# A change to a kernel

A Trainium2 kernel in Tile for eight cores. Each change is traced through the code before it is run; then its result is given, and at the end why.

## The inputs

From the reference program:

~~~python
D_MODEL = 1024
BATCH = 1
SEQ = 1024
DEPTH = 1
CTX_LEN = 256
GRID_W = 64
D_CONV = 1024
CONV_W = 3
N_HEADS = 8
DK = 64
DV = 128
D_MLSTM = N_HEADS * DV
D_FF = 4 * D_MODEL
CHUNK = 128
N_DIR = 2
N_BRANCH = 2
EPS = 1e-6
STATE_SPLITS = (N_HEADS * DK, D_MLSTM, N_DIR * N_HEADS, N_DIR * N_HEADS)
REST_SPLITS = (N_HEADS * DK, D_MLSTM, D_CONV, D_CONV, D_CONV, N_BRANCH * D_MODEL)
COL_SPLITS = STATE_SPLITS + REST_SPLITS
D_IN = sum(COL_SPLITS)
N_STATE_COLS = sum(STATE_SPLITS)
COL_OFFSETS = tuple(np.cumsum(COL_SPLITS)[:-1].tolist())
STATE_OFFSETS = tuple(np.cumsum(STATE_SPLITS)[:-1].tolist())
F_GATE_OFFSET = N_HEADS * DK + D_MLSTM + N_DIR * N_HEADS
kernel_name = "hybrid_conv_mlstm_prefix_dit"
_drawn_inputs = setup_float32
def setup_float32(seed: int = 0) -> dict:
    key = jax.random.key(0)
    ks = jax.random.split(key, 20)
    def nrm(k, shape, s):
        return jax.random.normal(k, shape, jnp.float32) * s
    b_in = nrm(ks[7], (DEPTH, D_IN), 0.02)
    b_in = b_in.at[:, F_GATE_OFFSET:F_GATE_OFFSET + N_DIR * N_HEADS].add(
        jnp.tile(jnp.linspace(3.0, 6.0, N_HEADS), N_DIR))
    return {
        "x": nrm(ks[0], (BATCH, SEQ, D_MODEL), 1.0),
        "c": nrm(ks[1], (BATCH, D_MODEL), 1.0),
        "ctx": nrm(ks[2], (BATCH, CTX_LEN, D_MODEL), 1.0),
        "c_ctx": nrm(ks[3], (D_MODEL,), 1.0),
        "w_mod": nrm(ks[4], (DEPTH, D_MODEL, 6 * D_MODEL), 0.5 * D_MODEL ** -0.5),
        "b_mod": nrm(ks[5], (DEPTH, 6 * D_MODEL), 0.02),
        "norm1_w": 1.0 + nrm(ks[6], (DEPTH, D_MODEL), 0.02),
        "w_in": nrm(ks[8], (DEPTH, D_MODEL, D_IN), D_MODEL ** -0.5),
        "b_in": b_in,
        "conv_w": nrm(ks[9], (DEPTH, CONV_W, D_CONV), 0.5),
        "mlstm_norm_w": 1.0 + nrm(ks[10], (DEPTH, D_MLSTM), 0.02),
        "w_conv_out": nrm(ks[11], (DEPTH, D_CONV, D_MODEL), D_CONV ** -0.5),
        "w_mlstm_out": nrm(ks[12], (DEPTH, D_MLSTM, D_MODEL), D_MLSTM ** -0.5),
        "w_out": nrm(ks[13], (DEPTH, D_MODEL, D_MODEL), D_MODEL ** -0.5),
        "norm2_w": 1.0 + nrm(ks[14], (DEPTH, D_MODEL), 0.02),
        "w_ff1": nrm(ks[15], (DEPTH, D_MODEL, D_FF), D_MODEL ** -0.5),
        "w_ff2": nrm(ks[16], (DEPTH, D_FF, D_MODEL), D_FF ** -0.5),
        "final_norm_w": 1.0 + nrm(ks[17], (D_MODEL,), 0.02),
    }
def setup_float32(seed=0):
    import zlib
    import numpy as np
    out = dict(_drawn_inputs(seed))
    spreads = {}
    factors = {'ctx': 24.792,
     'c_ctx': 27.344,
     'norm1_w': 6.798,
     'mlstm_norm_w': 64.0,
     'norm2_w': 48.784,
     'final_norm_w': 8.045,
     'w_mlstm_out': 3.082}
    for name, (base, spread) in spreads.items():
        noise = np.random.default_rng([zlib.crc32(name.encode()), seed]).standard_normal(out[name].shape)
        drawn = base * np.exp(spread * noise) if base else spread * noise
        out[name] = __import__('jax').numpy.asarray(drawn.astype(out[name].dtype))
    for name, factor in factors.items():
        out[name] = (out[name] * factor).astype(out[name].dtype)
    return out
def setup_inputs():
    return {k: jnp.asarray(v).astype(jnp.bfloat16) for k, v in setup_float32(0).items()}
~~~

## The kernel

This version passes the check below. Parts that the changes do not touch are left out, as marked.

~~~python
from contextlib import ExitStack
from concourse import bass, mybir
from concourse.libnrt import PhysicalAddress, get_dma_mask_from_physical, logical_to_physical_core_id
from concourse.kernels.custom_comms.mesh import tile_mesh_allgather_device, tile_mesh_alltoall_device
F32 = mybir.dt.float32
BF16 = mybir.dt.bfloat16
ACT = mybir.ActivationFunctionType
ALU = mybir.AluOpType
P = 128
T = 1024
D = 1024
KD = 8
# ... lines 13 to 19 stand in the diff
        "conv_w": (None, None, EIGHT),
        "mlstm_norm_w": (None, EIGHT),
    }
def rev(ap):
    return ap[:, ::-1]
def kernel(tc, ins, outs):
    nc = tc.nc
    out = outs[0]
    x, c, ctx, c_ctx = ins["x"][0], ins["c"][:, :], ins["ctx"][0], ins["c_ctx"][:]
    w_mod, b_mod = ins["w_mod"][0], ins["b_mod"][:, :]
    w_in, b_in = ins["w_in"][0], ins["b_in"][:, :]
    pid = nc.partition_id()
    with ExitStack() as es:
# ... lines 33 to 36 left out
        pool = lambda name, bufs=1: es.enter_context(tc.sbuf_pool(name=name, bufs=bufs))
        cst = pool("cst")
        big = pool("big")
        wp = pool("wp", 5)
        rot = pool("rot", 2)
        sm = pool("sm", 2)
        dram = es.enter_context(tc.tile_pool(name="dram", bufs=1, space=bass.MemoryType.DRAM))
        ps_mm = es.enter_context(tc.psum_pool(name="ps_mm", bufs=4))
        ps_tr = es.enter_context(tc.psum_pool(name="ps_tr", bufs=2))
        ps_sm = es.enter_context(tc.psum_pool(name="ps_sm", bufs=2))
        def mmt(shape, dt=F32, name="mm"):
            return ps_mm.tile(shape, dt, name=name, tag="mm")
        def trt(shape, dt=BF16, name="tr"):
            return ps_tr.tile(shape, dt, name=name, tag="tr")
        def smt(shape, dt=F32, name="sm"):
            return ps_sm.tile(shape, dt, name=name, tag="sm")
# ... lines 53 to 71 left out
        wr0 = big.tile([P, KD, 388], BF16, name="wr0", tag="wr0")
        wg = big.tile([P, KD, 32], BF16, name="wg")
        wmrg = big.tile([P, KD, 2, P], BF16, name="wmrg", tag="wmrg")
# ... lines 75 to 77 left out
        load_x(0)
        load_x(1)
        nc.sync.dma_start(out=wr0[:, :, 64:128], in_=wi_v[:, :, bass.ds(pid * 64, 64)])
# ... lines 81 to 100 stand in the diff
                                pattern=[[-1, P]], channel_multiplier=1)
        identb = cst.tile([P, P], BF16, name="identb")
        nc.gpsimd.tensor_copy(out=identb[:], in_=identf[:])
# ... lines 104 to 114 left out
        nc.gpsimd.dma_start(out=vec[0:8, :], in_=ins["norm1_w"][:, :].rearrange("o (k p) -> (o k) p", p=P))
        nc.gpsimd.dma_start(out=vec[8:16, :], in_=ins["norm2_w"][:, :].rearrange("o (k p) -> (o k) p", p=P))
        nc.gpsimd.dma_start(out=vec[16:19, :], in_=ins["conv_w"][0])
        nc.gpsimd.dma_start(out=vec[19:20, :], in_=ins["mlstm_norm_w"][:, :])
        nc.gpsimd.dma_start(out=vec[20:25, :], in_=bi_v[0, 1:6, bass.ds(pid * P, P)])
        nc.gpsimd.dma_start(out=vec[25:29, :], in_=bm_v[0, 2:6, bass.ds(pid * P, P)])
        def rsqrt(dst, ss, n, scale):
            t = sm.tile([P, n], F32, name="rs_t", tag="rs_t")
            nc.gpsimd.tensor_scalar(out=t[:], in0=ss, scalar1=scale, scalar2=EPS, op0=ALU.mult, op1=ALU.add)
            nc.gpsimd.tensor_tensor(out=dst, in0=t[:], in1=halfneg[:, 0:n], op=ALU.pow)
        ps_v = trt([P, 16], BF16, name="ps_v")
# ... lines 126 to 129 left out
        nc.scalar.activation(th[:], ct[:], ACT.Tanh, scale=0.5)
        hv = cst.tile([P, 16], F32, name="hv")
        nc.vector.tensor_scalar(out=hv[:], in0=ct[:], scalar1=0.5, scalar2=None, op0=ALU.mult)
        st = cst.tile([P, 2, KD], BF16, name="st")
        nc.vector.scalar_tensor_tensor(out=st[:].rearrange("p a k -> p (a k)"), in0=th[:], scalar=1.0, in1=hv[:],
                                       op0=ALU.add, op1=ALU.mult)
        ps_m1 = smt([2, 256], name="ps_m1")
        for k in range(KD):
            nc.tensor.matmul(ps_m1[:], lhsT=st[:, :, k], rhs=wmod1[:, k].rearrange("p s d -> p (s d)"),
# ... lines 139 to 143 left out
        tile_mesh_allgather_device(tc, m1r[:], m1s[:], "R a f -> S (R a) f", replica_groups=GROUPS)
        gate_dma = nc.sync.dma_start(out=wg[:], in_=wi_v[:, :, 1536:1568])
        tc.add_manual_dep(gate_dma.ins, m1_last.ins.name, mybir.DependencyInfo(mybir.DependencyClass.Sync, mybir.DependencyReason.DATA))
        nc.sync.dma_start(out=wr0[:, :, 0:64], in_=wi_v[:, :, bass.ds(pid * 64 + 1568, 64)])
        load_x(2)
        load_x(3)
        nc.sync.dma_start(out=wr0[:, :, 260:388], in_=w6[:, :, 0, bass.ds(pid * P, P)])
# ... lines 151 to 154 left out
        for s in range(2):
            nc.sync.dma_start(out=wmrg[:, :, s, :], in_=w6[:, :, 4 + s, bass.ds(pid * P, P)])
        wmod2 = big.tile([P, KD, 4, P], BF16, name="wmod2", tag="wmod2")
        for s in range(4):
            nc.sync.dma_start(out=wmod2[:, :, s, :], in_=wm_v[:, :, 2 + s, bass.ds(pid * P, P)])
        xo = big.tile([P, D], BF16, name="xo")
# ... lines 161 to 167 stand in the diff
        ss = cst.tile([P, 10], F32, name="ss")
        rstd = cst.tile([P, 10], F32, name="rstd")
        def sumsq(i):
            junk = rot.tile([P, D], BF16, name="junk", tag="junk", bufs=1)
            nc.scalar.activation(junk[:], xst[:, i, :], ACT.Square, accum_out=ss[:, i:i + 1])
        def tok_T(i):
            tp = trt([P, KD, P], BF16, name="tp")
            for k in range(KD):
                nc.tensor.transpose(tp[:, k], xst[:, i, k * P:(k + 1) * P], identb[:])
            if i in (5, 8):
                nc.scalar.copy(out=xT[:, :, i * P:(i + 1) * P], in_=tp[:])
# ... lines 179 to 196 left out
        nc.gpsimd.tensor_add(out=negib[:], in0=identf[:, 0:64], in1=identf[:, 64:128])
        nc.gpsimd.tensor_scalar(out=negib[:], in0=negib[:], scalar1=-1.0, scalar2=None, op0=ALU.mult)
# ... lines 199 to 206 left out
        G = cst.tile([P, 2, 2, 32], F32, name="G")
        nc.gpsimd.memset(G[:], 0.0)
        MR = cst.tile([1, 2, 2, 32], F32, name="MR")
# ... lines 210 to 219 stand in the diff
        nc.vector.tensor_copy(out=vt[:], in_=ps_w[:])
        nc.vector.tensor_copy(out=wr0[:, :, 256:260],
                              in_=wg[:].rearrange("p k (g h) -> p k g h", h=8)[:, :, :, bass.ds(pid, 1)].rearrange("p k g h -> p k (g h)"))
        nc.vector.tensor_copy(out=br[:, 256:260],
                              in_=bg[:].rearrange("p (g h) -> p g h", h=8)[:, :, bass.ds(pid, 1)].rearrange("p g h -> p (g h)"))
        nc.vector.tensor_scalar(out=wr0[:, :, 64:128], in0=wr0[:, :, 64:128], scalar1=0.125, scalar2=None, op0=ALU.mult)
        nc.vector.tensor_scalar(out=br[:, 64:128], in0=br[:, 64:128], scalar1=0.125, scalar2=None, op0=ALU.mult)
        ps_mt = smt([P, 2, 16], name="ps_mt")
        for s in range(2):
            nc.tensor.matmul(ps_mt[:, s], lhsT=m1r[:, s * P:(s + 1) * P], rhs=identf[0:16, 0:16], start=True, stop=True)
        modc = cst.tile([P, 2, KD, 2], F32, name="modc")
        nc.vector.tensor_copy(out=modc[:].rearrange("p s k a -> p s (k a)"), in_=ps_mt[:])
        scl = cst.tile([P, 2, KD], F32, name="scl")
        for a in range(2):
            nc.vector.scalar_tensor_tensor(out=scl[:, a], in0=modc[:, 1, :, a], scalar=1.0, in1=vt[:, 0:8],
                                           op0=ALU.add, op1=ALU.mult)
# ... lines 236 to 242 stand in the diff
            nc.vector.tensor_mul(out=gf[:], in0=wr0[:, :, 256:260], in1=scl[:, a, :].unsqueeze(2).to_broadcast([P, KD, 4]))
            nc.vector.tensor_copy(out=dst[:, :, go:go + 4], in_=gf[:])
            nc.vector.tensor_sub(out=dst[:, :, go + 4:go + 8], in0=gf[:], in1=dst[:, :, go:go + 4])
            for k in range(KD):
                nc.vector.tensor_scalar(out=dst[:, k, 0:256 - lo], in0=wr0[:, k, lo:256], scalar1=scl[:, a, k:k + 1], scalar2=None, op0=ALU.mult)
        cb = []
        for a, lo, hi in ((1, 64, 260), (0, 0, 388)):
            pc = mmt([P, 388], name="pcb")
            for k in range(KD):
                nc.tensor.matmul(pc[:, lo:hi], lhsT=shb[:, 0, k, a:a + 1].to_broadcast([P, P]), rhs=wr0[:, k, lo:hi], start=(k == 0), stop=False)
            for k in range(KD):
                nc.tensor.matmul(pc[:, 256:260], lhsT=shb[:, 1, k, a:a + 1].to_broadcast([P, P]), rhs=wr0[:, k, 256:260], start=False, stop=False)
            nc.tensor.matmul(pc[:, lo:hi], lhsT=onesb[:], rhs=br[:, lo:hi], start=False, stop=True)
            t = cst.tile([P, hi - lo], F32, name=f"cb{a}")
            nc.scalar.copy(out=t[:], in_=pc[:, lo:hi])
            cb.insert(0, t)
        cbx, cbc = cb
        for k in range(KD):
            nc.vector.tensor_scalar(out=wx[:, k, 264:392], in0=wr0[:, k, 260:388], scalar1=scl[:, 0, k:k + 1], scalar2=None, op0=ALU.mult)
        graw = cst.tile([P, 10, 8], F32, name="graw")
        to1 = big.tile([P, 8, P], BF16, name="to1")
        def proj_mm(i):
            psA = mmt([P, 392], name="psA")
            for k in range(KD):
                nc.tensor.matmul(psA[:], lhsT=xT[:, k, i * P:(i + 1) * P], rhs=wx[:, k, :], start=(k == 0), stop=(k == 7))
            return psA
        def proj_z(i, psA):
            r = rstd[:, i:i + 1]
            nc.vector.scalar_tensor_tensor(out=zsb[:, i, :, 0:128], in0=psA[:, 0:256].rearrange("p (b c) -> p b c", b=2), scalar=r,
                                           in1=cbx[:, 0:256].rearrange("p (b c) -> p b c", b=2), op0=ALU.mult, op1=ALU.add)
            tt = sm.tile([P, P], F32, name="tt", tag="tt")
            nc.vector.scalar_tensor_tensor(out=tt[:], in0=psA[:, 264:392], scalar=r, in1=cbx[:, 260:388], op0=ALU.mult, op1=ALU.add)
            nc.scalar.activation(to1[:, i - 2, :], tt[:], ACT.Tanh, scale=0.5)
        def proj_in(i):
            if i < 2:
# ... lines 278 to 281 left out
                nc.vector.scalar_tensor_tensor(out=zsb[:, i, 0, 64:128], in0=psA[:, 64:128], scalar=r, in1=cbc[:, 0:64], op0=ALU.mult, op1=ALU.add)
                nc.vector.scalar_tensor_tensor(out=zsb[:, i, 1, 0:128], in0=psA[:, 128:256], scalar=r, in1=cbc[:, 64:192], op0=ALU.mult, op1=ALU.add)
# ... lines 284 to 288 left out
        kqT = big.tile([P, KD, 130], BF16, name="kqT", tag="T2")[:, :, 0:P]
        def q_copy(g):
            nc.gpsimd.tensor_copy(out=zsb[:, 2 + 4 * g:6 + 4 * g, 0, 128:192], in_=zsb[:, 2 + 4 * g:6 + 4 * g, 0, 0:64])
        def qk_T(g):
            tq = trt([P, 2, 4, P], BF16, name="tq")
            for n in range(4):
                nc.tensor.transpose(tq[:, 0, n], zsb[:, 2 + 4 * g + n, 0, 0:128], identb[:])
            for n in range(4):
                nc.tensor.transpose(tq[:, 1, n], zsb[:, 2 + 4 * g + n, 0, 64:192], identb[:])
            nc.vector.tensor_copy(out=qT[0:64, 4 * g:4 * g + 4, :], in_=tq[0:64, 0])
            nc.scalar.copy(out=kqT[:, 4 * g:4 * g + 4, :], in_=tq[:, 1])
# ... lines 300 to 317 left out
        proj_in(6)
        tok_T(8)
# ... lines 320 to 327 stand in the diff
        hc = cst.tile([P, 2], F32, name="hc")
        def wcol(k, s):
            return wcv[:, k, s, :] if s < 3 else wmrg[:, k, s - 3, :]
        def conv_const():
# ... lines 332 to 334 left out
            nc.vector.tensor_add(out=cc3[:], in0=pcc[:], in1=vt[:, 20:25])
            nc.vector.tensor_scalar(out=hc[:], in0=cc3[:, 3:5], scalar1=0.5, scalar2=None, op0=ALU.mult)
        def conv_scale(lo, hi):
            for k in range(lo, hi):
                nc.vector.tensor_scalar(out=wcv[:, k], in0=wcv[:, k], scalar1=scl[:, 0, k:k + 1], scalar2=None, op0=ALU.mult)
        snd_c = big.tile([P, 8, P], BF16, name="snd_c")
        rcv_c = big.tile([P, 8, P], BF16, name="rcv_c")
        snd_m = big.tile([P, 8, 2, P], BF16, name="snd_m")
        rcv_m = big.tile([P, 8, 2, P], BF16, name="rcv_m")
        rB = big.tile([P, 2, 512], F32, name="rB", tag="rB")
        conv_ps = {}
        def rstd_rows(hh):
            pr = mmt([P, 4, P], name="pr")
            for n in range(4):
                for v in range(2):
                    nc.tensor.matmul(pr[:, n], lhsT=rh[:, v, hh * 4 + n:hh * 4 + n + 1].to_broadcast([P, P]), rhs=identb[:],
                                     start=(v == 0), stop=(v == 1))
            nc.scalar.copy(out=rB[:, hh], in_=pr[:].rearrange("p n t -> p (n t)"))
        def conv_mm(hh, s):
            pc = mmt([P, 512], name="pc")
            for k in range(KD):
                nc.tensor.matmul(pc[:], lhsT=wcol(k, s), rhs=xT[:, k, 256 + hh * 512:256 + hh * 512 + 512], start=(k == 0), stop=(k == 7))
            conv_ps[hh, s] = pc
        def conv_ev(hh, s):
            t = rot.tile([P, 512], BF16, name="ct", tag=f"ct{s}")
            nc.vector.tensor_mul(out=t[:], in0=conv_ps[hh, s][:], in1=rB[:, hh])
            conv_ps[hh, s] = t
        def conv_u(hh):
            gcs = rot.tile([P, 512], BF16, name="gcs", tag="gcs", bufs=1)
            nc.scalar.activation(gcs[:], conv_ps[hh, 1][:], ACT.Identity, bias=cc3[:, 1:2])
            u = rot.tile([P, 8, 64], BF16, name="u", tag="u", bufs=1)
            nc.vector.scalar_tensor_tensor(out=u[:].rearrange("p r w -> p (r w)"), in0=conv_ps[hh, 0][:], scalar=cc3[:, 0:1], in1=gcs[:],
                                           op0=ALU.add, op1=ALU.mult)
            conv_ps[hh, 'u'] = u
        def conv_g(hh):
            a2 = rot.tile([P, 8, 64], F32, name="a2", tag="junk", bufs=1)
            nc.scalar.activation(a2[:], conv_ps[hh, 'u'][:], ACT.Copy, scale=vt[:, 17:18])
            gbs = rot.tile([P, 512], BF16, name="gbs", tag="gbs", bufs=1)
            nc.scalar.activation(gbs[:], conv_ps[hh, 2][:], ACT.Identity, bias=cc3[:, 2:3])
            conv_ps[hh, 'g'] = a2, gbs
        def conv_out(hh):
            u, (a2, gbs) = conv_ps[hh, 'u'], conv_ps[hh, 'g']
            nc.vector.scalar_tensor_tensor(out=a2[:, :, 1:64], in0=u[:, :, 0:63], scalar=vt[:, 16:17], in1=a2[:, :, 1:64], op0=ALU.mult, op1=ALU.add)
            nc.vector.scalar_tensor_tensor(out=a2[:, :, 0:63], in0=u[:, :, 1:64], scalar=vt[:, 18:19], in1=a2[:, :, 0:63], op0=ALU.mult, op1=ALU.add)
            nc.gpsimd.tensor_mul(out=snd_c[:, hh * 4:(hh + 1) * 4, :], in0=gbs[:].rearrange("p (s t) -> p s t", t=P),
                                 in1=a2[:].rearrange("p (s r) w -> p s (r w)", s=4))
        def merge_ev(hh, s):
            t = sm.tile([P, 512], BF16, name="mg", tag="mg")
            nc.vector.tensor_mul(out=t[:], in0=conv_ps[hh, 3 + s][:], in1=rB[:, hh])
            nc.scalar.activation(snd_m[:, hh * 4:(hh + 1) * 4, s, :], t[:].rearrange("p (n t) -> p n t", t=P), ACT.Tanh, scale=0.5, bias=hc[:, s:s + 1])
# ... lines 385 to 389 left out
        nc.vector.tensor_mul(out=gs[:], in0=gs[:], in1=rstd[:].unsqueeze(2).to_broadcast([P, 10, 4]))
        for lo, hi, cbt, off in ((0, 2, cbc, 192), (2, 10, cbx, 256)):
            nc.vector.tensor_add(out=G[:].rearrange("p g d i -> p (g d) i")[:, :, lo:hi], in0=gs[:].rearrange("p i g -> p g i")[:, :, lo:hi],
                                 in1=cbt[:, off:off + 4].unsqueeze(2).to_broadcast([P, 4, hi - lo]))
# ... lines 394 to 400 left out
        nc.scalar.activation(ef[:], af[:], ACT.Exp, scale=-1.0)
# ... lines 402 to 406 left out
        nc.gpsimd.tensor_scalar(out=to1[:], in0=to1[:], scalar1=1.0, scalar2=None, op0=ALU.add)
# ... lines 408 to 410 left out
        lf = cst.tile([P, 64], F32, name="lf")
        nc.vector.scalar_tensor_tensor(out=lf[:], in0=fg, scalar=0.0, in1=lf1[:], op0=ALU.min, op1=ALU.subtract)
# ... lines 413 to 420 stand in the diff
        nc.tensor.matmul(ps_g[:, 1], lhsT=ig, rhs=antif[:], start=True, stop=True)
        nc.tensor.matmul(ps_g[:, 2], lhsT=lf[:], rhs=identf[:], start=True, stop=True)
# ... lines 423 to 429 left out
        nc.vector.tensor_tensor_scan(out=abm[:, 1], data0=onesf[:], data1=rows[:, 1], initial=0.0, op0=ALU.mult, op1=ALU.add)
        nc.vector.tensor_sub(out=abm[:, 0], in0=rows[:, 0], in1=abm[:, 1])
        nc.vector.tensor_tensor_scan(out=cm[:], data0=abm[:, 0], data1=abm[:, 0], initial=BIG, op0=ALU.max, op1=ALU.max)
        conv_mm(0, 0)
        qk_T(1)
        ps_c = smt([1, 2, 64], name="ps_c")
        nc.tensor.matmul(ps_c[:, 0], lhsT=cm[:, 127:128], rhs=identf[0:64, 0:64], start=True, stop=True)
        nc.tensor.matmul(ps_c[:, 1], lhsT=abm[:, 1, 127:128], rhs=identf[0:64, 0:64], start=True, stop=True)
# ... lines 438 to 442 left out
        for d in range(2):
            nc.vector.tensor_tensor_scan(out=MP[:, 0, d, 1:11], data0=crow[:, 0, d], data1=crow[:, 1, d],
                                         initial=0.0, op0=ALU.max, op1=ALU.add)
        nc.vector.tensor_sub(out=MP[:, 1, :, 0:10], in0=MP[:, 0, :, 1:11], in1=crow[:, 1])
        nc.vector.tensor_copy(out=MR[:, :, 0, 0:10], in_=MP[:, :, 0, 0:10])
        nc.vector.tensor_copy(out=MR[:, :, 1, 0:2], in_=MP[:, :, 1, 0:2][:, :, ::-1])
# ... lines 449 to 456 stand in the diff
        for d in range(2):
            nc.tensor.matmul(ps_b[:, 128:138], lhsT=hsel[:, d], rhs=dif[:, d], start=(d == 0), stop=(d == 1))
        nc.vector.tensor_scalar(out=abm[:, 2], in0=cm[:], scalar1=ps_b[0:64, 138:139], scalar2=None, op0=ALU.max)
        abt = cst.tile([64, 3, P], F32, name="abt")
        nc.vector.tensor_copy(out=abt[0:32], in_=abm[0:32])
        nc.vector.tensor_copy(out=abt[32:64], in_=abm[32:64, :, ::-1])
# ... lines 463 to 495 stand in the diff
        nc.vector.tensor_sub(out=Ev[:, 1], in0=mbv[:, 0, :, 0:10], in1=cols[:, 2, :, 0:10])
        nc.vector.scalar_tensor_tensor(out=Ev[:, 2], in0=cols[:, 1, :, 0:10], scalar=-1.0, in1=cols[:, 2, :, 0:10], op0=ALU.mult, op1=ALU.subtract)
        nc.vector.tensor_scalar(out=Ev[:, 2], in0=Ev[:, 2], scalar1=88.0, scalar2=None, op0=ALU.min)
        nc.vector.tensor_copy(out=E[:, 60:70], in_=mb[:, 128:138])
# ... lines 500 to 531 stand in the diff
                cc = cp * 2 + n
                nc.tensor.matmul(ps_d[:, n].rearrange("p d t -> p (d t)"), lhsT=identb[:], rhs=mask[:].rearrange("p d t -> p (d t)"), start=True, stop=False)
                for d in range(2):
                    r = d * 32 + cc + 2
                    for v in range(2):
                        nc.tensor.matmul(ps_d[:, n, d], lhsT=negib[:, r:r + 1].to_broadcast([P, P]), rhs=Mb[:, v, :], start=False, stop=(d == 1 and v == 1))
            for n in range(2):
                cc = cp * 2 + n
                for d in range(2):
                    nc.scalar.activation(Dt[:, cc, d], ps_d[:, n, d], ACT.Exp, bias=cols[:, 0, d, cc + 2:cc + 3])
        def dmul(cp):
# ... lines 543 to 568 stand in the diff
        hr = cst.tile([P, 8], F32, name="hr")
        y = big.tile([P, 8, P], BF16, name="y", tag="qs")
        def den(g):
            psd = smt([P, 4, 2], name="psd")
            for n in range(4):
                cc = 4 * g + n
                nc.tensor.matmul(psd[:, n], lhsT=qsT[:, cc], rhs=Cb[:, cc, :, 128], start=True, stop=False)
                for d in range(2):
                    nc.tensor.matmul(psd[:, n, d:d + 1], lhsT=Dt[:, cc, d], rhs=zsb[:, cc + 2, 1, 128:129], start=False, stop=(d == 1))
            dn = sm.tile([P, 4, 2], F32, name="dn", tag="dn")
            nc.vector.scalar_tensor_tensor(out=dn[:], in0=psd[:], scalar=-1.0, in1=EXv[:, 2, :, 4 * g + 2:4 * g + 6].rearrange("p d j -> p j d"),
                                           op0=ALU.mult, op1=ALU.max)
# ... lines 581 to 583 left out
        def hnum(cp):
            ps_n = mmt([P, 2, 2, P], name="ps_n")
            for n in range(2):
                cc = 2 * cp + n
                nc.tensor.matmul(ps_n[:, n], lhsT=qsT[:, cc], rhs=Cb[:, cc, :, 0:128], start=True, stop=False)
                for d in range(2):
                    nc.tensor.matmul(ps_n[:, n, d], lhsT=Dt[:, cc, d], rhs=zsb[:, cc + 2, 1, 0:128], start=False, stop=(d == 1))
            return ps_n
        def hsum(cp, ps_n, dn):
            for n in range(2):
                cc = 2 * cp + n
                hf = sm.tile([P, P], F32, name="hf", tag="hf")
                nc.scalar.mul(out=hf[:], in_=ps_n[:, n, 0], mul=dn[:, cc % 4, 0:1])
                nc.vector.scalar_tensor_tensor(out=hA[:, cc], in0=ps_n[:, n, 1], scalar=dn[:, cc % 4, 1:2], in1=hf[:], op0=ALU.mult, op1=ALU.add)
            for n in range(2):
                cc = 2 * cp + n
                hj = sm.tile([P, P], BF16, name="hj", tag="hj")
                nc.scalar.activation(hj[:], hA[:, cc], ACT.Square, accum_out=hss[:, cc:cc + 1])
        def yfin(g):
            for cc in range(4 * g, 4 * g + 4):
                nc.vector.scalar_tensor_tensor(out=y[:, cc], in0=hA[:, cc], scalar=hr[:, cc:cc + 1], in1=to1[:, cc, :], op0=ALU.mult, op1=ALU.mult)
        def ysend(g):
            ty = trt([P, 4, P], BF16, name="ty")
            for n in range(4):
                nc.tensor.transpose(ty[:, n], y[:, 4 * g + n], identb[:])
            nc.scalar.mul(out=snd_b[:, 4 * g:4 * g + 4, :], in_=ty[:], mul=wnh[:])
# ... lines 610 to 638 stand in the diff
        conv_mm(1, 4)
# ... lines 640 to 655 stand in the diff
                ps = mmt([P, 4, P], name=name)
                for n in range(4):
# ... lines 658 to 664 stand in the diff
        mT = big.tile([P, KD, P], BF16, name="mT", tag="qs")
# ... lines 666 to 677 stand in the diff
        mod2 = cst.tile([P, 16], F32, name="mod2")
        nc.scalar.copy(out=mod2[:], in_=ps_2[:])
        h2T = big.tile([P, KD, 130], BF16, name="h2T", tag="T2")
        nc.gpsimd.tensor_copy(out=h2T[:, :, P:P + 1], in_=mod2[:, 0:8].unsqueeze(2))
        s2 = cst.tile([P, 8], F32, name="s2")
        nc.gpsimd.tensor_scalar(out=s2[:], in0=mod2[:, 8:16], scalar1=1.0, scalar2=None, op0=ALU.add)
        nc.gpsimd.tensor_mul(out=s2[:], in0=s2[:], in1=vt[:, 8:16])
        po = [mmt([P, 512], name="psO") for _ in range(2)]
        for kh in range(2):
# ... lines 687 to 694 stand in the diff
        g1f = g1[:].rearrange("p k d -> p (k d)")
        hv2 = [slice(0, 512), slice(512, 1024)]
        def res_b(hf):
            nc.vector.tensor_add(out=x1b[:, hv2[hf]], in0=x1[:, hv2[hf]], in1=xo[:, hv2[hf]])
        def res_f(hf):
            nc.gpsimd.tensor_add(out=x1[:, hv2[hf]], in0=x1[:, hv2[hf]], in1=xo[:, hv2[hf]])
            junk = rot.tile([P, D], BF16, name="junk", tag="junk", bufs=1)
            nc.scalar.activation(junk[:, 0:512], x1[:, hv2[hf]], ACT.Square, accum_out=s4[:, hf:hf + 1])
        def h2_T(hf):
            t = trt([P, 4, P], BF16, name="th2")
            for k in range(4):
                nc.tensor.transpose(t[:, k], x1b[:, (hf * 4 + k) * P:(hf * 4 + k + 1) * P], identb[:])
            return t
        def h2_ev(hf, t):
            nc.vector.tensor_mul(out=h2T[:, hf * 4:hf * 4 + 4, 0:P], in0=t[:], in1=s2[:, hf * 4:hf * 4 + 4].unsqueeze(2).to_broadcast([P, 4, P]))
        def mul1(hf):
            nc.vector.scalar_tensor_tensor(out=x1[:, hv2[hf]], in0=po[hf][:], scalar=0.5, in1=g1f[:, hv2[hf]], op0=ALU.mult, op1=ALU.mult)
# ... lines 712 to 719 left out
        uT = big.tile([P, 32, P], BF16, name="uT", tag="wmod2")
        pf_ps = {}
        def ff1(t, ks):
            fs = range(3 * t, min(3 * t + 3, 32))
            if t not in pf_ps:
                pf_ps[t] = mmt([P, 3, 129], name="pf")
            for q, f in enumerate(fs):
                for k in ks:
# ... lines 728 to 734 stand in the diff
            pf = pf_ps[t]
            a = relu_buf[:, t % 2, 0:n * P]
            for q in range(n):
                nc.vector.scalar_tensor_tensor(out=a[:, q * P:(q + 1) * P], in0=sigB[:], scalar=cf[:, 3 * t + q:3 * t + q + 1], in1=pf[:, q, 0:P], op0=ALU.mult, op1=ALU.add)
# ... lines 739 to 750 left out
        nc.gpsimd.tensor_scalar(out=sq[:], in0=sq[:], scalar1=1.0 / D, scalar2=EPS, op0=ALU.mult, op1=ALU.add)
        sg = sm.tile([P, 2], F32, name="sg")
        nc.gpsimd.tensor_tensor(out=sg[:], in0=sq[:].to_broadcast([P, 2]), in1=pw[:], op=ALU.pow)
# ... lines 754 to 756 left out
        ps_r = smt([P, P], name="ps_r")
        for v in range(2):
            nc.tensor.matmul(ps_r[:], lhsT=sgh[:, v:v + 1].to_broadcast([P, P]), rhs=identb[:], start=(v == 0), stop=(v == 1))
        sigB = cst.tile([P, P], F32, name="sigB")
        nc.scalar.copy(out=sigB[:], in_=ps_r[:])
# ... lines 762 to 769 left out
        x2 = big.tile([P, D], F32, name="x2", tag="wmrg")
        fin = big.tile([P, D], BF16, name="fin", tag="m2")
        xw = big.tile([P, 1024], F32, name="xw", tag="rB")[:, 0:512]
        for hf in range(2):
            sl = slice(hf * 512, hf * 512 + 512)
            pz = mmt([P, 512], name="pz")
            for kq in range(4):
# ... lines 777 to 783 stand in the diff
            nc.scalar.activation(junk[:, 0:512], x2[:, sl], ACT.Square, accum_out=s4[:, 2 + hf:3 + hf])
            if hf == 0:
# ... lines 786 to 791 left out
        nc.vector.scalar_tensor_tensor(out=fin[:, 512:1024], in0=x2[:, 512:1024], scalar=r3[:], in1=fw[:, 512:1024], op0=ALU.mult, op1=ALU.mult)
        every = big.tile([P, 10, D], BF16, name="every", tag="xT")[:, 0:8]
        out_v = out[0].rearrange("(r p) d -> p r d", p=P)
        with tc.collective(replica_groups=GROUPS, shared_outs=[every], sems=2) as cc:
            phys = [logical_to_physical_core_id(lg, 0, trn_type="TRN2") for lg in range(8)]
            n_in = sum(bin(get_dma_mask_from_physical(p, phys[0])).count("1") for p in phys[1:])
            for arm in tc.SwitchCoreId([ET.Pool], n=512):
                rank = arm.logical % 8
                if rank:
                    src = int(arm) % 128
                    dst = logical_to_physical_core_id(arm.logical - rank, arm.node_id_4, trn_type="TRN2")
                    pa = PhysicalAddress.from_phys(dst, node_id=arm.node_id_4)
                    mask = get_dma_mask_from_physical(src, dst)
                    for n in range(2):
                        cc.remote_dma(every[n * 64:n * 64 + 64, rank, :], fin[n * 64:n * 64 + 64, :], remote_sem=cc.sems[n], pid=pa.pnc, routing_id=pa.rid, dma_engine_mask=mask)
# ... lines 807 to 814 left out
~~~

## The check

Each version is built for the chip and then run in the instruction-level simulator with its race detector on. The run must end, and the outputs must be finite and agree with the reference within bounds. A version can fail by a data race, a semaphore race, a deadlock, NaN or inf, wrong values, a read of memory that it has not written, or a refusal by the build. The simulator fills memory that was never written with NaN and refuses most reads of bytes that still belong to an earlier tile. Tile gives a tile its slot at its first write; tiles of one tag take their slots in the order in which the code first writes them, while other ready work may be reordered; a deadlock over slots is found when the kernel is built.

## Change 1, to the kernel above

~~~diff
--- before.py
+++ after.py
@@ -13,7 +13,6 @@
 EPS = 1e-6
 BIG = -1.0e30
 GROUPS = [list(range(8))]
-NSLOT = 9
 EIGHT = ("core_a", "core_b", "hbm")
 def input_shard_spec():
     return {
@@ -81,20 +80,20 @@
         nc.sync.dma_start(out=wr0[:, :, 128:256], in_=wi_v[:, :, bass.ds(pid * P + 512, P)])
         def kview(w, half):
             return w.rearrange("(k p) n -> p k n", p=P)[:, :, half * 512:(half + 1) * 512]
-        srcs = [kview(ins["w_conv_out"][0], hf) for hf in range(2)]
-        srcs += [kview(ins["w_mlstm_out"][0], hf) for hf in range(2)]
+        srcs = [kview(ins["w_mlstm_out"][0], hf) for hf in range(2)]
+        srcs += [kview(ins["w_conv_out"][0], hf) for hf in range(2)]
         srcs += [kview(ins["w_out"][0], hf) for hf in range(2)]
         srcs += [ins["w_ff1"][0].rearrange("(k p) n -> p k n", p=P)[:, :, nb * 512:(nb + 1) * 512] for nb in range(8)]
         srcs += [ins["w_ff2"][0][kq * 1024:(kq + 1) * 1024, hf * 512:(hf + 1) * 512].rearrange("(k p) n -> p k n", p=P)
                  for hf in range(2) for kq in range(4)]
-        wts = []
-        slots = [wp.tile([P, KD, 512], BF16, name=f"ws{i}", tag=f"ws{i}", bufs=1)[:] for i in range(5)]
-        def stream(n=1):
-            for _ in range(n):
-                if len(wts) < len(srcs):
-                    t = slots[len(wts) % NSLOT]
-                    nc.sync.dma_start(out=t, in_=srcs[len(wts)])
-                    wts.append(t)
+        wts = {}
+        def load(idx, slot):
+            wts[idx] = slot
+            return nc.sync.dma_start(out=slot, in_=srcs[idx])
+        def recycle(idx):
+            nxt = len(wts)
+            if nxt < len(srcs):
+                load(nxt, wts[idx])
         identf = cst.tile([P, P], F32, name="identf")
         nc.gpsimd.memset(identf[:], 0.0)
         nc.gpsimd.affine_select(out=identf[:], in_=identf[:], compare_op=ALU.not_equal, fill=1.0, base=0,
@@ -161,7 +160,8 @@
         nc.sync.dma_start(out=xo[:], in_=x[bass.ds(pid * P, P), :])
         fw = cst.tile([P, D], BF16, name="fw")
         nc.sync.dma_start(out=fw[:], in_=ins["final_norm_w"][:].rearrange("(o d) -> o d", o=1).to_broadcast([P, D]))
-        stream(5)
+        for i in range(5):
+            load(i, wp.tile([P, KD, 512], BF16, name=f"ws{i}", tag=f"ws{i}", bufs=1)[:])
         zsb = big.tile([P, 4096], BF16, name="zsb", tag="zsb")[:, 0:3840].rearrange("p (i b c) -> p i b c", i=10, b=2)
         qT = big.tile([P, 8, P], BF16, name="qT", tag="m2")
         xT = big.tile([P, KD, 1280], BF16, name="xT", tag="xT")
@@ -210,10 +210,10 @@
         nc.gpsimd.memset(MR[:], 0.0)
         MP = cst.tile([1, 2, 2, 12], F32, name="MP")
         nc.gpsimd.memset(MP[:], 0.0)
-        Cb = big.tile([P, 8, 2, 129], BF16, name="Cb")
+        Cb = big.tile([P, 2064], BF16, name="Cb", tag="Cb")[:].rearrange("p (c d v) -> p c d v", c=8, d=2)
         nc.gpsimd.memset(zsb[:, :, 1, 128:129], 1.0)
         nc.gpsimd.memset(qT[64:128], 0.0)
-        nc.gpsimd.memset(Cb[:], 0.0)
+        nc.gpsimd.memset(Cb, 0.0)
         ps_w = trt([P, 29], BF16, name="ps_w")
         nc.tensor.transpose(ps_w[:], vec[:], identb[0:29, 0:29])
         vt = cst.tile([P, 29], F32, name="vt")
@@ -236,7 +236,7 @@
         shb = cst.tile([P, 2, KD, 2], BF16, name="shb")
         nc.vector.tensor_copy(out=shb[:, 0], in_=modc[:, 0])
         nc.vector.tensor_sub(out=shb[:, 1], in0=modc[:, 0], in1=shb[:, 0])
-        wx = big.tile([P, KD, 392], BF16, name="wx")
+        wx = big.tile([P, KD, 512], BF16, name="wx", tag="wx")[:, :, 0:392]
         wc = big.tile([P, KD, 200], BF16, name="wc", tag="wc")
         for a, dst, go, lo in ((1, wc, 192, 64), (0, wx, 256, 0)):
             gf = sm.tile([P, KD, 4], F32, name="gf", tag="gf")
@@ -320,8 +320,8 @@
         proj_in(7)
         tok_T(9)
         wl1 = big.tile([P, 2, KD, 640], BF16, name="wl1", tag="xst")
-        slots += [wl1[:, 0, :, 0:512], wl1[:, 1, :, 0:512]]
-        stream(2)
+        for i in range(2):
+            load(6 + i, wl1[:, i, :, 0:512])
         proj_in(8)
         pcc = smt([P, 5], name="pcc")
         cc3 = cst.tile([P, 5], F32, name="cc3")
@@ -413,8 +413,10 @@
         conv_scale(3, 8)
         rstd_rows(0)
         rstd_rows(1)
-        for k in range(KD):
-            nc.scalar.activation(wmrg[:, k], wmrg[:, k], ACT.Copy, scale=scl[:, 0, k:k + 1])
+        def merge_scale(lo, hi):
+            for k in range(lo, hi):
+                nc.scalar.activation(wmrg[:, k], wmrg[:, k], ACT.Copy, scale=scl[:, 0, k:k + 1])
+        merge_scale(0, 5)
         ig = G[:, 0].rearrange("p d j -> p (d j)")
         ps_g = smt([64, 4, P], name="ps_g")
         nc.tensor.matmul(ps_g[:, 0], lhsT=ig, rhs=identf[:], start=True, stop=True)
@@ -449,8 +451,12 @@
         nc.vector.tensor_copy(out=MR[:, :, 1, 2:10], in_=MP[:, :, 1, 2:10][:, :, ::-1])
         dif = cst.tile([1, 2, 10], F32, name="dif")
         nc.vector.tensor_sub(out=dif[:], in0=MP[:, 0, :, 0:10], in1=MP[:, 1, :, 0:10])
-        conv_mm(0, 1)
-        conv_ev(0, 0)
+        ps_m2 = smt([P, 4], name="ps_m2")
+        for q in range(4):
+            for k in range(KD):
+                nc.tensor.matmul(ps_m2[:, q:q + 1], lhsT=wmod2[:, k, q, :], rhs=st[:, 0, k:k + 1], start=(k == 0), stop=(k == 7))
+        m2c = cst.tile([P, 4], F32, name="m2c")
+        nc.vector.tensor_add(out=m2c[:], in0=ps_m2[:], in1=vt[:, 25:29])
         ps_b = smt([P, 139], name="ps_b")
         nc.tensor.matmul(ps_b[:, 0:128], lhsT=onesf[0:1, :], rhs=MR[:].rearrange("o s d j -> o (s d j)"), start=True, stop=True)
         nc.tensor.matmul(ps_b[0:64, 138:139], lhsT=MR[:, 0].rearrange("o d j -> o (d j)"), rhs=onesf[0:1, 0:1], start=True, stop=True)
@@ -463,33 +469,28 @@
         mb = cst.tile([P, 138], F32, name="mb")
         nc.scalar.copy(out=mb[:], in_=ps_b[:, 0:138])
         mbv = mb[:, 0:128].rearrange("p (s d j) -> p s d j", s=2, d=2)
+        conv_ev(0, 0)
+        ps_s0 = trt([P, 4, P], F32, name="ps_s")
+        ps_s1 = trt([P, 4, P], F32, name="ps_s")
+        for g, ps_s in ((0, ps_s0), (1, ps_s1)):
+            for n in range(4):
+                nc.tensor.matmul(ps_s[:, n], lhsT=kqT[:, 4 * g + n, :], rhs=qT[:, 4 * g + n, :], start=True, stop=True)
+        ps_mr = smt([4, P], name="ps_mr")
+        nc.tensor.matmul(ps_mr[:], lhsT=m2c[:], rhs=identf[:], start=True, stop=True)
+        m2s = cst.tile([4, P], F32, name="m2s")
+        nc.scalar.copy(out=m2s[:], in_=ps_mr[:])
+        m2d = dram.tile([8, 4, P], F32, name="m2d")
         Mr = cst.tile([64, 2, P], F32, name="Mr")
         nc.gpsimd.tensor_copy(out=Mb[0:64, 0], in_=abt[:, 2])
         nc.gpsimd.tensor_sub(out=Mr[:, 0], in0=abt[:, 2], in1=Mb[0:64, 0])
         nc.gpsimd.tensor_copy(out=Mb[0:64, 1], in_=Mr[:, 0])
         nc.gpsimd.tensor_copy(out=Mb[64:128, 0], in_=Mb[0:64, 1])
         nc.gpsimd.tensor_sub(out=Mb[0:64, 1], in0=Mr[:, 0], in1=Mb[0:64, 1])
-        ps_m2 = smt([P, 4], name="ps_m2")
-        for q in range(4):
-            for k in range(KD):
-                nc.tensor.matmul(ps_m2[:, q:q + 1], lhsT=wmod2[:, k, q, :], rhs=st[:, 0, k:k + 1], start=(k == 0), stop=(k == 7))
-        m2c = cst.tile([P, 4], F32, name="m2c")
-        nc.vector.tensor_add(out=m2c[:], in0=ps_m2[:], in1=vt[:, 25:29])
-        conv_mm(0, 2)
-        ps_mr = smt([4, P], name="ps_mr")
-        nc.tensor.matmul(ps_mr[:], lhsT=m2c[:], rhs=identf[:], start=True, stop=True)
-        m2s = cst.tile([4, P], F32, name="m2s")
-        nc.scalar.copy(out=m2s[:], in_=ps_mr[:])
-        m2d = dram.tile([8, 4, P], F32, name="m2d")
-        tile_mesh_allgather_device(tc, m2d[:].rearrange("r s p -> (r s) p"), m2s[:], "R a f -> S (R a) f", replica_groups=GROUPS)
-        conv_ev(0, 1)
-        conv_u(0)
         ps_k = smt([P, 3, 64], name="ps_k")
         for q in range(3):
             nc.tensor.matmul(ps_k[:, q], lhsT=abt[:, q], rhs=identf[0:64, 0:64], start=True, stop=True)
         cols = cst.tile([P, 3, 2, 32], F32, name="cols")
         nc.scalar.copy(out=cols[:].rearrange("p q d j -> p q (d j)"), in_=ps_k[:])
-        conv_ev(0, 2)
         E = cst.tile([P, 70], F32, name="E")
         Ev = E[:, 0:60].rearrange("p (q d j) -> p q d j", q=3, d=2)
         nc.vector.tensor_sub(out=Ev[:, 0], in0=cols[:, 0, :, 0:10], in1=mbv[:, 1, :, 0:10])
@@ -500,32 +501,37 @@
         EX = cst.tile([P, 70], F32, name="EX")
         nc.scalar.activation(EX[:], E[:], ACT.Exp)
         EXv = EX[:, 0:60].rearrange("p (q d j) -> p q d j", q=3, d=2)
-        conv_g(0)
-        ps_s0 = trt([P, 4, P], F32, name="ps_s")
-        ps_s1 = trt([P, 4, P], F32, name="ps_s")
-        for g, ps_s in ((0, ps_s0), (1, ps_s1)):
-            for n in range(4):
-                nc.tensor.matmul(ps_s[:, n], lhsT=kqT[:, 4 * g + n, :], rhs=qT[:, 4 * g + n, :], start=True, stop=True)
-        conv_mm(1, 0)
         kw = big.tile([P, 1600], BF16, name="kw", tag="wc")[:, 0:1280].rearrange("p (i d k) -> p i d k", i=10, d=2)
         for lo, hi in ((0, 5), (5, 10)):
             nc.vector.tensor_mul(out=kw[:, lo:hi], in0=zsb[:, lo:hi, 0, 64:128].unsqueeze(2).to_broadcast([P, hi - lo, 2, 64]),
                                  in1=EXv[:, 0, :, lo:hi].rearrange("p d j -> p j d").unsqueeze(3).to_broadcast([P, hi - lo, 2, 64]))
         qs = big.tile([P, 8, 2, 64], BF16, name="qs", tag="qs")
-        nc.vector.tensor_mul(out=qs[:], in0=zsb[:, 2:10, 0, 0:64].unsqueeze(2).to_broadcast([P, 8, 2, 64]),
+        nc.gpsimd.tensor_mul(out=qs[:], in0=zsb[:, 2:10, 0, 0:64].unsqueeze(2).to_broadcast([P, 8, 2, 64]),
                              in1=EXv[:, 1, :, 2:10].rearrange("p d j -> p j d").unsqueeze(3).to_broadcast([P, 8, 2, 64]))
-        conv_out(0)
-        U = big.tile([P, 1552], F32, name="U", tag="wr0")[:, 0:1290].rearrange("p (j v) -> p j v", v=129)
-        for i0, n in ((0, 2), (2, 3), (8, 2), (5, 3)):
-            ps_u = smt([P, 3, 129], name="ps_u")
-            for q in range(n):
-                nc.tensor.matmul(ps_u[:, q], lhsT=kw[:, i0 + q].rearrange("p d k -> p (d k)"), rhs=zsb[:, i0 + q, 1, 0:129], start=True, stop=True)
-            nc.scalar.copy(out=U[0:64, i0:i0 + n, :], in_=ps_u[0:64, 0:n])
-            p1 = 0 if i0 == 0 else 12 - i0 - n
-            nc.scalar.copy(out=U[64:128, p1:p1 + n, :][:, ::-1, :], in_=ps_u[64:128, 0:n])
         wnh = cst.tile([P, 1], F32, name="wnh")
         nc.gpsimd.tensor_scalar(out=wnh[:], in0=vt[:, 19:20], scalar1=0.5, scalar2=None, op0=ALU.mult)
+        tile_mesh_allgather_device(tc, m2d[:].rearrange("r s p -> (r s) p"), m2s[:], "R a f -> S (R a) f", replica_groups=GROUPS)
+        m2r = cst.tile([16, P], F32, name="m2r")
+        nc.sync.dma_start(out=m2r[0:8, :], in_=m2d[:, 1, :])
+        nc.sync.dma_start(out=m2r[8:16, :], in_=m2d[:, 2, :])
+        load(5, big.tile([P, KD, 512], BF16, name="ws5", tag="wmod2")[:])
+        load(8, big.tile([P, KD, 512], BF16, name="ws8", tag="wx")[:])
+        conv_mm(0, 1)
+        conv_mm(0, 2)
+        conv_ev(0, 1)
+        U = big.tile([P, 1552], F32, name="U", tag="wr0")[:, 0:1161].rearrange("p (j v) -> p j v", v=129)
         Dt = big.tile([P, 8, 2, P], BF16, name="Dt", tag="wmod1")
+        pu = {}
+        def upd(g):
+            pu[g] = smt([P, 3, 129], name="ps_u")
+            for q in range(3):
+                j = 3 * g + q
+                jb = 1 - j if j < 2 else 11 - j
+                nc.tensor.matmul(pu[g][0:64, q], lhsT=kw[:, j, 0, :], rhs=zsb[:, j, 1, 0:129], start=True, stop=True)
+                nc.tensor.matmul(pu[g][64:128, q], lhsT=kw[:, jb, 1, :], rhs=zsb[:, jb, 1, 0:129], start=True, stop=True)
+        def states(lo, hi):
+            for j in range(lo, hi):
+                nc.vector.scalar_tensor_tensor(out=U[:, j], in0=U[:, j - 1], scalar=EX[:, 60 + j:61 + j], in1=pu[j // 3][:, j % 3], op0=ALU.mult, op1=ALU.add)
         def dmat(cp):
             ps_d = mmt([P, 2, 2, P], name="ps_d")
             for n in range(2):
@@ -543,26 +549,32 @@
             ps_s = (ps_s0, ps_s1)[cp // 2]
             nc.vector.tensor_mul(out=Dt[:, 2 * cp:2 * cp + 2], in0=Dt[:, 2 * cp:2 * cp + 2],
                                  in1=ps_s[:, 2 * (cp % 2):2 * (cp % 2) + 2].unsqueeze(2).to_broadcast([P, 2, 2, P]))
+        upd(0)
+        upd(1)
         dmat(0)
-        conv_ev(1, 0)
-        conv_mm(1, 1)
-        for j in range(1, 9):
-            nc.vector.scalar_tensor_tensor(out=U[:, j], in0=U[:, j - 1], scalar=EX[:, 60 + j:61 + j], in1=U[:, j], op0=ALU.mult, op1=ALU.add)
-        nc.gpsimd.tensor_copy(out=Cb[0:64, :, 0, :], in_=U[0:64, 1:9, :])
-        nc.vector.tensor_copy(out=Cb[64:128, :, 1, :], in_=U[64:128, 1:9, :][:, ::-1, :])
+        nc.vector.tensor_copy(out=U[:, 0], in_=pu[0][:, 0])
+        states(1, 5)
+        nc.scalar.copy(out=Cb[0:64, 0:4, 0, :], in_=U[0:64, 1:5, :])
+        nc.scalar.copy(out=Cb[64:128, 4:8, 1, :], in_=U[64:128, 1:5, :][:, ::-1, :])
+        upd(2)
+        conv_mm(1, 0)
+        states(5, 9)
+        nc.scalar.copy(out=Cb[0:64, 4:8, 0, :], in_=U[0:64, 5:9, :])
+        nc.vector.tensor_copy(out=Cb[64:128, 0:4, 1, :], in_=U[64:128, 5:9, :][:, ::-1, :])
+        conv_ev(0, 2)
         tqs = smt([P, 8, P], BF16, name="tqs")
         for cc in range(8):
             nc.tensor.transpose(tqs[:, cc], qs[:, cc].rearrange("p d k -> p (d k)"), identb[:])
         qsT = big.tile([P, 8, P], BF16, name="qsT")
+        dmat(1)
+        dmul(0)
         nc.vector.tensor_copy(out=qsT[:], in_=tqs[:])
-        dmul(0)
-        dmat(1)
+        dmat(2)
         dmul(1)
-        conv_ev(1, 1)
-        dmat(2)
-        dmul(2)
         dmat(3)
-        snd_b = big.tile([P, 8, P], BF16, name="snd_b")
+        merge_scale(5, 8)
+        conv_ev(1, 0)
+        snd_b = big.tile([P, KD, 130], BF16, name="snd_b", tag="T2")[:, :, 0:P]
         rcv_b = big.tile([P, 8, P], BF16, name="rcv_b")
         hA = big.tile([P, 1552], F32, name="hA", tag="wr0")[:, 0:1024].rearrange("p (c d) -> p c d", d=P)
         hss = cst.tile([P, 8], F32, name="hss")
@@ -610,29 +622,38 @@
         dn0 = den(0)
         n0 = hnum(0)
         n1 = hnum(1)
+        conv_mm(1, 1)
         hsum(0, n0, dn0)
+        dmul(2)
+        hsum(1, n1, dn0)
         dmul(3)
-        hsum(1, n1, dn0)
         rsqrt(hr[:, 0:4], hss[:, 0:4], 4, 1.0 / P)
-        conv_mm(1, 2)
-        conv_u(1)
         dn1 = den(1)
         n2 = hnum(2)
         n3 = hnum(3)
-        conv_ev(1, 2)
+        conv_mm(1, 2)
+        conv_u(0)
+        yfin(0)
         hsum(2, n2, dn1)
-        yfin(0)
         hsum(3, n3, dn1)
         rsqrt(hr[:, 4:8], hss[:, 4:8], 4, 1.0 / P)
+        ysend(0)
+        conv_ev(1, 1)
+        conv_g(0)
         conv_mm(0, 3)
+        conv_u(1)
+        yfin(1)
+        ysend(1)
+        tile_mesh_alltoall_device(tc, rcv_b[:], snd_b[:], replica_groups=GROUPS)
+        g2 = big.tile([P, 1032], F32, name="g2", tag="Cb")[:, 0:1024].rearrange("p (k d) -> p k d", d=P)
+        nc.sync.dma_start(out=g2, in_=m2d[:, 3, :].unsqueeze(0).to_broadcast([P, KD, P]))
+        load(9, big.tile([P, KD, 512], BF16, name="ws9", tag="zsb")[:])
+        conv_ev(1, 2)
+        conv_out(0)
+        conv_mm(0, 4)
         conv_g(1)
-        ysend(0)
-        yfin(1)
         conv_out(1)
-        conv_mm(0, 4)
-        ysend(1)
         tile_mesh_alltoall_device(tc, rcv_c[:], snd_c[:], replica_groups=GROUPS)
-        tile_mesh_alltoall_device(tc, rcv_b[:], snd_b[:], replica_groups=GROUPS)
         merge_ev(0, 0)
         conv_mm(1, 3)
         merge_ev(0, 1)
@@ -640,16 +661,14 @@
         merge_ev(1, 0)
         merge_ev(1, 1)
         tile_mesh_alltoall_device(tc, rcv_m[:].rearrange("p r s d -> p r (s d)"), snd_m[:].rearrange("p r s d -> p r (s d)"), replica_groups=GROUPS)
+        tick = cst.tile([P, 1], BF16, name="tick")
+        arrived = nc.gpsimd.tensor_copy(out=tick[:], in_=rcv_m[:, 0, 0, 0:1])
         g1 = big.tile([P, KD, P], F32, name="g1", tag="wmrg")
-        nc.sync.dma_start(out=g1[:], in_=m2d[:, 0, :].unsqueeze(0).to_broadcast([P, KD, P]))
-        m2r = cst.tile([16, P], F32, name="m2r")
-        nc.sync.dma_start(out=m2r[0:8, :], in_=m2d[:, 1, :])
-        nc.sync.dma_start(out=m2r[8:16, :], in_=m2d[:, 2, :])
-        g2 = big.tile([P, 2 * KD, P], F32, name="g2", tag="zsb")[:, 0:KD]
-        nc.sync.dma_start(out=g2, in_=m2d[:, 3, :].unsqueeze(0).to_broadcast([P, KD, P]))
+        first = nc.sync.dma_start(out=g1[:], in_=m2d[:, 0, :].unsqueeze(0).to_broadcast([P, KD, P]))
+        tc.add_manual_dep(first.ins, arrived.ins.name, mybir.DependencyInfo(mybir.DependencyClass.Sync, mybir.DependencyReason.DATA))
         wl2 = big.tile([P, 2, KD, 640], BF16, name="wl2", tag="xT")
-        slots += [wl2[:, 0, :, 0:512], wl2[:, 1, :, 0:512]]
-        stream(2)
+        for i in range(2):
+            load(10 + i, wl2[:, i, :, 0:512])
         def projT(src, w0, name):
             pss = []
             for half in range(2):
@@ -658,7 +677,7 @@
                     for k in range(KD):
                         nc.tensor.matmul(ps[:, n], lhsT=wts[w0 + half][:, k, n * P:(n + 1) * P], rhs=src[:, k, :], start=(k == 0), stop=(k == 7))
                 pss.append(ps)
-                stream()
+                recycle(w0 + half)
             return pss
         ma = big.tile([P, 12, P], F32, name="ma", tag="wcv")[:, 0:8]
         mbt = big.tile([P, 1552], F32, name="mbt", tag="wr0")[:, 0:1024].rearrange("p (r d) -> p r d", d=P)
@@ -666,12 +685,12 @@
         def gate(dst, hf, s, ps):
             nc.vector.scalar_tensor_tensor(out=dst[:, hf * 4:hf * 4 + 4, :], in0=rcv_m[:, hf * 4:hf * 4 + 4, s, :], scalar=1.0, in1=ps[:],
                                            op0=ALU.add, op1=ALU.mult)
-        pa = projT(rcv_c, 0, "psY")
-        pb = projT(rcv_b, 2, "psY")
+        pb = projT(rcv_b, 0, "psY")
+        pa = projT(rcv_c, 2, "psY")
         for hf in range(2):
             sl = slice(hf * 4, hf * 4 + 4)
+            gate(mbt, hf, 1, pb[hf])
             gate(ma, hf, 0, pa[hf])
-            gate(mbt, hf, 1, pb[hf])
             nc.vector.tensor_add(out=mT[:, sl], in0=ma[:, sl], in1=mbt[:, sl])
         ps_2 = smt([P, 16], name="ps_2")
         nc.tensor.matmul(ps_2[:], lhsT=m2r[:], rhs=identf[0:16, 0:16], start=True, stop=True)
@@ -687,8 +706,8 @@
             for hf in range(2):
                 for k in range(kh * 4, kh * 4 + 4):
                     nc.tensor.matmul(po[hf][:], lhsT=mT[:, k, :], rhs=wts[4 + hf][:, k, :], start=(k == 0), stop=(k == 7))
-                if kh:
-                    stream()
+                if kh and hf == 0:
+                    recycle(4)
         x1 = big.tile([P, D], F32, name="x1", tag="wmod1")
         x1b = big.tile([P, D], BF16, name="x1b", tag="m2")
         s4 = cst.tile([P, 4], F32, name="s4")
@@ -728,7 +747,7 @@
                     nc.tensor.matmul(pf_ps[t][:, q], lhsT=wts[6 + f // 4][:, k, (f % 4) * P:(f % 4 + 1) * P], rhs=h2T[:, k, 0:129],
                                      start=(q == 0 and k == 0), stop=(q == len(fs) - 1 and k == 7))
                 if 7 in ks and f % 4 == 3:
-                    stream()
+                    recycle(6 + f // 4)
         relu_buf = big.tile([P, 2, 512], F32, name="relu_buf", tag="rB")
         def ff1_ev(t):
             n = min(3, 32 - 3 * t)
@@ -777,7 +796,6 @@
                 for k in range(KD):
                     nc.tensor.matmul(pz[:], lhsT=uT[:, kq * 8 + k, :], rhs=wts[14 + hf * 4 + kq][:, k, :], start=(kq == 0 and k == 0),
                                      stop=(kq == 3 and k == 7))
-                stream()
             nc.vector.scalar_tensor_tensor(out=x2[:, sl], in0=pz[:], scalar=sg[:, 1:2], in1=g2.rearrange("p k d -> p (k d)")[:, sl], op0=ALU.mult, op1=ALU.mult)
             nc.vector.tensor_add(out=x2[:, sl], in0=x2[:, sl], in1=x1[:, sl])
             junk = rot.tile([P, D], BF16, name="junk", tag="junk", bufs=1)
~~~

### Trace

1. Hunks in order.
 - NSLOT goes. `srcs` becomes mlstm 0-1, conv 2-3, out 4-5, ff1 6-13, ff2 14-21.
 - `wts` becomes a dict with `load`/`recycle`.
 - `load(0..4)` fill ws0-ws4.
 - Cb becomes a flat view under tag Cb.
 - wx widens to 512 columns under tag wx.
 - wl1 takes loads 6 and 7.
 - `merge_scale` is split (0,5)/(5,8).
 - ps_m2/m2c move before ps_b.
 - ps_s0/ps_s1 and ps_mr/m2s move up; the m2d allgather moves after qs.
 - qs moves to GpSimd.
 - m2r loads, ws5 (tag wmod2) and ws8 (tag wx) are added.
 - ps_u becomes `upd`/`states`, and the Cb copies are split.
 - snd_b takes tag T2.
 - The conv, head-output and send order is rearranged; g2 takes tag Cb and ws9 tag zsb.
 - tick/arrived gate g1; wl2 takes loads 10 and 11.
 - pb precedes pa; recycles replace streams.

2. Weight indices. Is every key loaded before its matmul? Explicit loads cover 0-4, 6, 7, 5, 8, 9, 10, 11, so `len(wts)` is 12 when `projT` starts. `recycle(0)` loads 12, then 1→13, 2→14, 3→15. The kh=1, hf=0 branch does `recycle(4)`→16. In ff1, `recycle(6 + f // 4)` gives 6→17, 7→18, 8→19, 9→20, 10→21; at 11, 12 and 13, `nxt` is 22 = len(srcs) and nothing happens. ff1 reads `wts[6..13]` and ff2 reads `wts[14..21]`: all present, each written into a tile whose last matmul stands earlier in the code. `pb = projT(rcv_b, 0)` meets mlstm weights and `pa = projT(rcv_c, 2)` conv weights, so data and order agree.

3. Is slot 5 clobbered? ws5 lives under wmod2, where uT (32·128·2 = 8192 B) comes next. Index 5 is never recycled, and uT's first write waits for ws5's release after the `po[1]` matmuls. ws5 itself waits for the ps_m2 matmuls, the printed readers of wmod2.

4. Shared tags and bytes. wx is 8·512·2 = 8192 B, equal to ws8; wx is read by `proj_mm`, whose calls precede `load(8)`. zsb is 4096·2 = 8192 B, equal to ws9; its last readers, den(1) and hnum(3), stand before `load(9)`. Cb is 2064·2 = 4128 B and g2 1032·4 = 4128 B; its readers are the same den/hnum calls. snd_b joins T2 between kqT (last read by the ps_s matmuls) and h2T (first written after mod2). wx grows by 1920 B and snd_b's own 2048 B disappear, so space barely moves. snd_b's view has row step 130; `snd_b[:, 4g:4g+4, :]` stays inside. The exchange helper's body is not shown, so how it handles that step is not judged.

5. `upd` on real indices. Is the backward permutation kept? The old code put items 0,1 reversed at p1=0, and (2,3) at p1=7 reversed, thus j = 11 − item. New `jb`: j=0→1, j=1→0, j=2→9, j=5→6, j=8→3. These match. U only needs j 0..8 (9·129 = 1161). Each pu tile takes 3·129·4 = 1548 B, within one bank. The two matmuls of each q write partitions 0-63 and 64-127. Each has `start=True, stop=True`; the Trainium skill's PSUM page says `first_mm` clears bits and not data over bank × written quadrants, so q=0's finished data survives q=1. Nothing accumulates.

6. `states`. U[:,0] is copied over all 128 partitions from `pu[0][:, 0]`. j=1 reads U[:,0], EX column 61, pu[0][:,1]; j=4 reads pu[1][:,1]; j=8 reads pu[2][:,2] and EX column 68 of 70. Only one tensor input lies in PSUM. Cb copies: rows 0:64 chunk c gets U[c+1]; rows 64:128 chunks 4-7 get U[4..1] and chunks 0-3 get U[8..5], as the old full reverse gave. The untouched halves keep the memset zero.

7. Slots of tag sm (two). ps_m2, ps_b, ps_mr, ps_k, pu0, pu1, pu2, tqs, psd. ps_mr takes ps_m2's slot after `m2c`; ps_k takes ps_b's after mb and `abm[:, 2]`. pu2 takes pu0's, free after state 2; tqs takes pu1's, free after state 5. Each release precedes the next claim in code, so there is no cycle.

8. Slots of tag tr. ps_s0 and ps_s1 hold both until dmul. The next printed trt is ysend(0), after dmul(0) to dmul(3).

9. Slots of tag mm (four). From pc01: pc01, pc02, dmat0, pc10, dmat1, dmat2, dmat3, hnum0, hnum1, pc11, hnum2, hnum3, pc12, pc03; from dmat1 on, each finds a slot whose last reads precede it in the code. hnum3 takes hnum0's after hsum(0), pc12 hnum1's after hsum(1), and pc03 hnum2's after hsum(2). The four psY follow the merge evictions, and the two psO follow gates.

10. One-buffer rot tags. conv_u(1) now stands before conv_out(0), yet `u` has `bufs=1`. Does u(1) wait on a reader that waits on it? conv_out(0) needs u(0), a2(0), gbs(0), all written by conv_u(0)/conv_g(0); a2(1) and gbs(1) first appear in conv_g(1), after conv_out(0). Nothing conv_out(0) needs depends on u(1). Its two Vector reads of u(0) are ready work that can be placed ahead while u(1) lacks a slot. This is a delay, not a cycle. gcs(1) is consumed only inside conv_u(1), and the intervening yfin(1), ysend(1) and exchange do not use u.

11. Values read after moves. conv_u(1) finds ct0/ct1 of half 1 already evicted; conv_g(1) follows conv_ev(1,2). den(0) follows dmul(0) and dmul(1); den(1) follows dmul(2) and dmul(3). yfin(1) follows the second rsqrt. `merge_scale(5, 8)` precedes conv_mm(0,3), the first printed conv_mm of scaled wmrg. Where conv_const runs is left out.

12. Engine legality. qs on GpSimd reads zsb and EXv, both SBUF, and writes SBUF. tick reads rcv_m on GpSimd, SBUF again. The tracked data dependencies carry the cross-engine waits.

13. Collectives and SP queue. The allgather reads m2s, written by ScalarE before it; m2r and g2 read m2d after it. g1 waits on `arrived`, which waits on rcv_m. The rcv_m sends need merge_ev only, nothing behind g1 on SP, so no loop across cores. All cores issue gather, b, c, m in one order. Whether the helper's send of snd_b is complete when Tile frees T2 rests on an unprinted body; the Trainium skill does not say.

14. No fault follows from the printed lines. The riskiest accesses are u(1), closed by conv_out(0) needing only half-0 tiles, and h2T over snd_b, closed by the T2 slot order at the h2T copy. A leftover hidden `stream()` call cannot be ruled out, but nothing printed points to one. The forecast is a pass.

Verdict before the run: it passes the check (chance of passing: 80 in 100).

### Result

The version deadlocked.

~~~text
concourse.bass_interp.DeadlockException: Deadlock detected!
Tile u_1215 (needed by I-1216, InstTensorScalarPtr from kernel.py::366) is waiting for a slot of tag 'u' (without tag= or offset=, a tile's tag is its name) of pool 'rot' (bufs=1); all of that tag's slots are held by u_1163.
If the tiles on a line above must be live at the same time, raise bufs= for their tag or give some of them another tag.
Core 0, ins I-1217, InstTensorScalarPtr from kernel.py::616 deadlocked waiting for instruction I-1216, InstTensorScalarPtr from kernel.py::366 to start in instruction I-1217
Core 0, ins I-1218, InstTensorScalarPtr from kernel.py::616 deadlocked waiting for instruction I-1217, InstTensorScalarPtr from kernel.py::616 to start in instruction I-1218
Core 0, ins I-1219, InstTensorScalarPtr from kernel.py::616 deadlocked waiting for instruction I-1218, InstTensorScalarPtr from kernel.py::616 to start in instruction I-1219
Core 0, ins I-1222, InstMatmult from kernel.py::620 deadlocked waiting for instruction I-1217, InstTensorScalarPtr from kernel.py::616 to complete in instruction I-1222
Core 0, ins I-1223, InstMatmult from kernel.py::620 deadlocked waiting for instruction I-1218, InstTensorScalarPtr from kernel.py::616 to complete in instruction I-1223
Core 0, ins I-1223, InstMatmult from kernel.py::620 deadlocked waiting for instruction I-1222, InstMatmult from kernel.py::620 to start in instruction I-1223
Core 0, ins I-1224, InstMatmult from kernel.py::620 deadlocked waiting for instruction I-1223, InstMatmult from kernel.py::620 to start in instruction I-1224
Core 0, ins I-1224, InstMatmult from kernels/tile_own_
~~~

## Trying a fix

The message names u_1215, which I-1216 at line 366, the `scalar_tensor_tensor` of `conv_u(1)`, must write. Tag 'u' has `bufs=1`, and u_1163 from `conv_u(0)` holds the slot. Its last readers are the two Vector instructions of `conv_out(0)`, which the change left behind `conv_u(1)`. I-1217 to I-1219 at line 616 (`yfin(1)`) wait in turn for I-1216 to start; I-1222 to I-1224 at line 620 (`ysend(1)`) wait behind them, and the message is then cut. Vector work behind I-1216 is therefore held, the releasing reads included, so step 10's mere delay is a cycle. `conv_u(1)` must follow `conv_out(0)`. Moving it down keeps the b exchange first and takes no space, unlike a second buffer. gcs, gbs and a2 already alternate correctly.

~~~diff
--- before.py
+++ after.py
@@ -642,5 +642,4 @@
         conv_g(0)
         conv_mm(0, 3)
-        conv_u(1)
         yfin(1)
         ysend(1)
@@ -651,4 +650,5 @@
         conv_ev(1, 2)
         conv_out(0)
+        conv_u(1)
         conv_mm(0, 4)
         conv_g(1)
~~~

Both reads of u(0) now precede the write of u(1), and `conv_g(1)` still follows it. The evicted half-1 tiles live longer, but their tags have two buffers and no third claimant; no byte is added. The ps_mm order is unchanged. What may still show is a fault that the build stop hid: the 130-column row step of snd_b in the exchange, or a left-out line. These leave moderate risk. Chance of passing: 77 in 100.

The patched version passed the check.

The run confirms that writing `conv_u(1)` after `conv_out(0)` removes the deadlock and that no second fault was hidden; the patched version was not run on a chip. The patch cures the fault for the check. It gives up the place of `conv_u(1)` ahead of `yfin(1)` and the b exchange, and keeps the rest of the change. Writing `conv_out(0)` before `conv_u(1)` at its earlier place would also put the reads ahead of the write.

## Why change 1 failed

The deciding rule has two parts: a tag with `bufs=1` has one slot, as the code declares, and a Vector write that waits for that slot can hold Vector instructions written after it. The message shows this for I-1217 to I-1219 of `yfin(1)`. It is cut before it names the reads of `conv_out(0)`; that they are held too follows from the slot never being released, and the passing patch bears it out. Before the change, `conv_out(0)` stood well ahead of `conv_u(1)`, so the old tile was released without any later instruction having to pass a blocked one.

On a chip. The build stops while the instructions are being ordered, so no program exists and nothing reaches a chip.

The trace in hindsight. Step 10 reached the right tile and asked the right question, then closed it wrongly: "Its two Vector reads of u(0) are ready work that can be placed ahead while u(1) lacks a slot. This is a delay, not a cycle." It checked only data dependencies, and assumed that ready work which may be reordered would in fact pass a blocked write on the same engine.

The printed code had the warning: `bufs=1` on `u`, and a Vector write in `conv_u(1)` that stood ahead of the Vector reads in `conv_out(0)`. No printed line ensures that those reads overtake the write.

Step 14 repeats the error by calling u(1) "closed by conv_out(0) needing only half-0 tiles". The order of first writes in step 9 holds, and the patched version leaves that order as it was.

To carry over. When a change reorders calls that use a `bufs=1` tag, check whether every reader of the old tile is written before the next tile's first write. Where one is not, do not count on it to overtake the blocked write on the same engine, and see that it does not wait for work that stands behind that write.
